# A change to a kernel

A Trainium2 kernel in raw Bass. Each change is traced through the code before it is run; then its result is given, and at the end why.

## The inputs

From the reference program:

~~~python
D_MODEL = 1024
BATCH = 1
SEQ = 1024
DEPTH = 1
DEC_BATCH = 1
DEC_SEQ = 32
PAST_LEN = 128
CHUNK = 64
Q_BLOCK = 128
T_BLOCK = 256
N_MEM = 256
EPS = 1e-6
NEG_INF = -1e30
MLA_HEADS = 8
MLA_Q_LORA = 384
MLA_KV_LORA = 256
MLA_NOPE = 64
MLA_ROPE = 32
MLA_V = 64
ROPE_THETA = 10000.0
MLA_SCALE = (MLA_NOPE + MLA_ROPE) ** -0.5
DIFF_HEADS = 8
DIFF_DH = 32
DIFF_V = 2 * DIFF_DH
DIFF_SCALE = DIFF_DH ** -0.5
MEM_HEADS = 4
MEM_DH = 128
MEM_SCALE = MEM_DH ** -0.5
PEER_HEADS = 8
PEER_NKEYS = 128
PEER_EXPERTS = PEER_NKEYS * PEER_NKEYS
PEER_DKEY = 256
PEER_HALF = PEER_DKEY // 2
PEER_TOPK = 16
BR_A = MLA_HEADS * MLA_V
BR_B = DIFF_HEADS * DIFF_V
BR_M = MEM_HEADS * MEM_DH
IN_SIZES = (MLA_Q_LORA, MLA_KV_LORA, MLA_ROPE, DIFF_HEADS * 2 * DIFF_DH, DIFF_HEADS * 2 * DIFF_DH, BR_B, BR_M)
IN_WIDTH = MLA_Q_LORA + MLA_KV_LORA + MLA_ROPE + 3 * DIFF_HEADS * 2 * DIFF_DH + BR_M
kernel_name = "streaming_hybrid_mla_diffattn_peer_step"
~~~

The reference program's inputs, by name, type and shape:

~~~text
x_prompt: float32 [1, 1024, 1024]
x_sample: float32 [1, 32, 1024]
cache_mla_ckv: float32 [1, 1, 128, 256]
cache_mla_krope: float32 [1, 1, 128, 32]
cache_diff_k: float32 [1, 1, 128, 8, 64]
cache_diff_v: float32 [1, 1, 128, 8, 64]
cache_mem_k: float32 [1, 1, 256, 4, 128]
cache_mem_v: float32 [1, 1, 256, 4, 128]
mem_prompt: float32 [1, 256, 1024]
norm_mix: float32 [1, 1024]
w_in: float32 [1, 1024, 2720]
mla_q_norm: float32 [1, 384]
w_uq: float32 [1, 384, 768]
mla_kv_norm: float32 [1, 256]
w_uk: float32 [1, 256, 512]
w_uv: float32 [1, 256, 512]
diff_lq1: float32 [1, 32]
diff_lk1: float32 [1, 32]
diff_lq2: float32 [1, 32]
diff_lk2: float32 [1, 32]
diff_subln: float32 [1, 64]
norm_mem: float32 [1, 1024]
w_mem_kv: float32 [1, 1024, 1024]
w_br_a: float32 [1, 512, 1024]
w_br_b: float32 [1, 512, 1024]
w_br_m: float32 [1, 512, 1024]
w_gate: float32 [1, 1024, 3072]
b_gate: float32 [1, 3072]
w_o: float32 [1, 1024, 1024]
norm_ffn: float32 [1, 1024]
peer_wq: float32 [1, 1024, 2048]
peer_subkeys: float32 [1, 8, 2, 128, 128]
peer_u: float32 [1, 16384, 1024]
peer_v: float32 [1, 16384, 1024]
norm_final: float32 [1024]
~~~

## The kernel

This version passes the check below. Parts that the changes do not touch are left out, as marked.

~~~python
# ... lines 1 to 4 stand in the diff
from concourse import mybir
F32 = mybir.dt.float32
I32 = mybir.dt.int32
U32 = mybir.dt.uint32
ALU = mybir.AluOpType
ACT = mybir.ActivationFunctionType
AX = mybir.AxisListType.X
P = 128
D = 1024
DC = D // P
SEQ, DEC, PAST = 1024, 32, 128
TOK = SEQ + DEC
TILES = -(-TOK // P)
ROWS = TILES * P
PAD_ROWS = ROWS + 2 * P
CACHE = ROWS
KEYS = ROWS + PAST
MEM = 256
EPS = 1e-6
# ... lines 24 to 29 stand in the diff
MEM_HEADS, MDH = 4, 128
MLA_SCALE = QK ** -0.5
DIFF_SCALE = DDH ** -0.5
MEM_SCALE = MDH ** -0.5
CHUNK = 64
TOPK = 16
KEY_TILES = SEQ // P
SAMPLE = KEY_TILES
# ... lines 38 to 47 stand in the diff
HALF_BR = BR // 2
A_CHUNKS = [(Z_CQ, Q_LORA), (Z_KV, KV_LORA + ROPE)]
A_CHUNKS += [(lo + HALF_BR * i, HALF_BR) for lo in (Z_DQ, Z_MQ, Z_DK, Z_DV) for i in range(2)]
class Span:
    def __init__(self, i, tiles, place):
        self.i, self.tiles, self.nt, self.place = i, list(tiles), len(tiles), place
        self.sample = SAMPLE in tiles
        self.prompt = self.nt - self.sample
        self.rows = [min(P, TOK - t * P) for t in tiles]
        self.lo, self.n, self.width = place * P, sum(self.rows), self.nt * P
        self.keys = (max(t for t in tiles if t < SAMPLE) + 1) * P
        self.cols = slice(self.lo, self.lo + self.width)
    def own(self, k):
        return slice(self.tiles[k] * P, (self.tiles[k] + 1) * P)
RUNS = ((0, 1), (2, 3, 4, SAMPLE), (5, 6, 7))
SPANS = [Span(i, run, sum(len(r) for r in RUNS[:i])) for i, run in enumerate(RUNS)]
ORDER = [t for run in RUNS for t in run]
STAGES = [(sp.i, name) for sp in SPANS for name in ("inputs", "memory", "attend", "merge", "out", "score")
          if name != "memory" or sp.i == 0]
# ... lines 67 to 72 stand in the diff
class InputsOrder:
    def __init__(self, sp):
        nt = sp.nt
# ... lines 76 to 84 left out
        at = self.units.index(("dk", 2 * nt - 1)) + 1
        self.units[at:at] = [("dkturn", i) for i in range(nt)]
        mm = [(name, i) for i in range(nt) for name in ("cq", "kv")]
        turn = [("h", 2 * i + j) for i in range(nt) for j in range(2)]
# ... lines 89 to 100 left out
        self.turn = {key: n for n, key in enumerate(turn)}
# ... lines 102 to 105 left out
        self.turns, self.mms = len(turn), len(mm)
# ... lines 107 to 114 left out
class AttendOrder:
    BLOCKS = 4
    def __init__(self, sp):
        self.nt, self.jobs, self.slots = sp.nt, [], []
        for g in range(PAIRS):
            for kind, heads in (("mla", 2), ("diff", 2), ("mem", 1)):
                for u in range(heads):
                    for t in sp.tiles:
                        keys = MEM if kind == "mem" else (t + 1) * P if t < KEY_TILES else SAMPLE_KEYS
                        self.jobs.append((g, kind, u, t, keys, len(self.slots)))
# ... lines 125 to 131 stand in the diff
                self.turn[j] = self.turns
                self.turns += self.groups(j)
# ... lines 134 to 142 left out
    def slots_of(self, j):
        return 2 if self.jobs[j][1] == "diff" else 1
A_OF = [InputsOrder(sp) for sp in SPANS]
C_OF = [AttendOrder(sp) for sp in SPANS]
UNITS = 2 * BRANCHES
D_UNITS = (DC // 2) * UNITS
# ... lines 149 to 155 stand in the diff
BLOCK = 2 * TOPK
V_LAG = 48
STEPS = U_SLOTS + V_LAG + 4
AHEAD = 1
GOAL = 24 + 4 * TOPK
QUADS = BLOCK // 4
GROUP = [(at, t, h) for at, t in enumerate(ORDER) for h in range(2 if t == SAMPLE else HEADS)]
FIRST = [next(n for n, g in enumerate(GROUP) if g[0] == at) for at in range(TILES)] + [GROUPS_ALL]
# ... lines 164 to 166 left out
    return next(sp for sp in SPANS if t in sp.tiles)
def tile_end(at):
    return FIRST[at + 1] * TOPK - 1 + V_LAG
class Kernel:
    def __init__(self, nc, ctx, a, s):
        self.nc, self.a, self.s, self.ctx = nc, a, s, ctx
        self.memory()
        self.semaphores()
# ... lines 175 to 181 stand in the diff
        self.ident = keep("ident", [P, P])
# ... lines 183 to 188 stand in the diff
        self.g_o, self.neg_lam = keep("g_o", [P, VD]), keep("neg_lam", [P, 1])
        self.lam_sum, self.lam_exp, self.subln = keep("lam_sum", [P, 2]), keep("lam_exp", [P, 2]), keep("subln", [P, VD])
        self.A, self.C, self.D, self.E, self.F = [], [], [], [], []
        with ExitStack() as ctx:
# ... lines 193 to 202 stand in the diff
                    self.A.append(self.inputs_memory(ctx, sp, sb))
            with ExitStack() as outer:
# ... lines 205 to 213 stand in the diff
                    self.E.append(self.out_memory(inner, sp, sb))
                with ExitStack() as inner:
                    self.F.append(self.score_memory(inner, sp, sb, first))
                self.E[-1]["h2T"] = self.F[-1]["h2T"] = h2T
        def psum(name, cols):
            return self.ctx.enter_context(nc.psum_tensor(name, [P, cols], F32))
        self.ps_s = [psum(f"scores{i}", D) for i in range(2)]
# ... lines 221 to 226 stand in the diff
        m["w_uq"] = sb(ctx, f"A_w_uq{i}", [P, Q_LORA // P, HEADS * QK])
        m["w_uk"], m["w_uv"] = (sb(ctx, f"A_w_{n}{i}", [P, KV_LORA // P, BR]) for n in ("uk", "uv"))
# ... lines 229 to 232 left out
        m["ms"], m["root"], m["rs"] = (sb(ctx, f"A_{n}{i}", [P, 3 * nt]) for n in ("ms", "root", "rs"))
# ... lines 234 to 242 left out
        m["flat"] = [sb(ctx, f"A_flat{i}_{k}", [P, 512]) for k in range(2)]
        m["q_sb"], m["k_sb"] = sb(ctx, f"A_q_sb{i}", [P, HEADS, QK]), sb(ctx, f"A_k_sb{i}", [P, HEADS, QK])
        m["kT"], m["qT"] = sb(ctx, f"A_kT{i}", [P, HEADS, P]), sb(ctx, f"A_qT{i}", [P, HEADS, P])
# ... lines 246 to 250 left out
        for name, shape in (("w_kv", [P, DC, 2 * BR]),
                            ("g_mem", [P, D]), ("cmk", [P, 2, BR]), ("cdk", [P, BR]), ("ckv", [P, KV_LORA]), ("ckr", [P, ROPE]),
                            ("sub", [P, 2 * HEADS, P]), ("mem", [P, 2, D]), ("mn", [P, 2, D]), ("ms", [P, 2]), ("root", [P, 2]),
                            ("rs", [P, 2]), ("memT", [P, 2, DC, P]), ("ckvT", [P, KV_LORA]), ("cmkT", [P, MEM_HEADS, MEM]),
                            ("mkT", [P, MEM_HEADS, MEM]), ("cdkT", [P, 4, P]), ("subT", [P, 2 * HEADS, P]), ("k_sb", [P, HEADS, QK]),
                            ("v_sb", [P, BR]), ("kT", [P, HEADS, P]), ("mk", [P, 2, BR]), ("mv", [P, 2, BR])):
            m[name] = sb(ctx, f"B_{name}", shape)
        return m
    def attend_memory(self, ctx, sp, sb):
# ... lines 260 to 266 stand in the diff
        m["q_diff"], m["k_diff"] = sb(ctx, f"C_q_diff{i}", [P, sp.width]), sb(ctx, f"C_k_diff{i}", [P, kw])
# ... lines 268 to 270 left out
        top = max(sp.keys, MEM)
        m["probs"] = [sb(ctx, f"C_probs{i}_{k}", [P, top]) for k in range(6)]
# ... lines 273 to 298 stand in the diff
        m["w_q"] = [first[0], sb(ctx, f"F_w_q{i}_1", [P, DC, QUERY])]
        m["skT"] = [first[1][:, 0:2, 0:P], sb(ctx, f"F_skT{i}_1", [P, 2, P])]
        m["qT"] = [sb(ctx, f"F_qT{i}_{k}", [P, 2, sp.n]) for k in range(2)]
# ... lines 302 to 327 left out
        self.ms, self.root, self.rs = keep("G_ms", [P, 1]), keep("G_root", [P, 1]), keep("G_rs", [P, 1])
    def semaphores(self):
        nc = self.nc
        def sem(name):
# ... lines 332 to 337 stand in the diff
            sem(n) for n in ("iota_done", "dist_done", "dist_cut", "lam_summed", "lam_exped"))
        self.a_x, self.a_w, self.a_up, self.a_g = two("a_x"), two("a_w"), sem("a_up"), sem("a_g")
        self.a_squares, self.a_roots, self.a_normed = sem("a_squares"), sem("a_roots"), sem("a_normed")
# ... lines 341 to 344 left out
        self.a_k_out, self.a_q_out, self.a_dkT_out = sem("a_k_out"), sem("a_q_out"), sem("a_dkT_out")
# ... lines 346 to 349 left out
        self.b_keys, self.b_stored = sem("b_keys"), sem("b_stored")
        self.c_mla, self.c_vmla, self.c_diff, self.c_mem = two("c_mla"), sem("c_vmla"), sem("c_diff"), sem("c_mem")
# ... lines 352 to 359 stand in the diff
            sem(n) for n in ("e_projected", "e_added", "e_squares", "e_roots"))
        self.e_normed, self.e_turned, self.e_turn_out = sem("e_normed"), sem("e_turned"), sem("e_turn_out")
# ... lines 362 to 379 left out
        self.c_slot0 = sums([len(o.slots) for o in C_OF])
        self.c_job0 = sums([len(o.jobs) for o in C_OF])
        self.c_mix0 = sums([o.mixed[-1] for o in C_OF])
        self.c_turn0 = sums([o.turns for o in C_OF])
# ... lines 384 to 393 left out
        for sp in SPANS:
# ... lines 395 to 409 left out
        for sp in SPANS:
# ... lines 411 to 429 left out
        for _ in dense:
# ... lines 431 to 435 left out
        for _ in steps:
# ... lines 437 to 439 left out
        for sp in SPANS:
# ... lines 441 to 448 left out
        at = AT[i, name]
# ... lines 450 to 456 left out
    def pool(self, pool):
# ... lines 458 to 461 left out
        pool.affine_select(out=ident[:, :], in_=ident[:, :], compare_op=ALU.not_equal, fill=1.0, base=0,
                           pattern=[[-1, P]], channel_multiplier=1).then_inc(self.made, 1)
# ... lines 464 to 470 left out
        pool.iota(steps, pattern=[[1, D]], base=P - D, channel_multiplier=-1).then_inc(self.iota_done, 1)
# ... lines 472 to 477 stand in the diff
        for k in range(U_SLOTS + V_LAG):
# ... lines 479 to 487 left out
            if v >= 0:
# ... lines 489 to 491 left out
                if v >= SLOTS_G and v % 4 == 0:
# ... lines 493 to 498 stand in the diff
    def load_x(self, eng, sp, t):
# ... lines 500 to 502 left out
    def load_w_in(self, eng, sp, c):
        lo, n = A_CHUNKS[c]
# ... lines 505 to 515 left out
    def inputs_sp(self, eng, sp):
        m, o, a, s, i, nt = self.A[sp.i], A_OF[sp.i], self.a, self.s, sp.i, sp.nt
# ... lines 518 to 536 left out
        eng.wait_ge(self.a_turn_out, self.a_turn0[i] + 2 * nt)
# ... lines 538 to 543 stand in the diff
            n = o.mm[key]
            eng.wait_ge(self.a_act, self.a_act0[i] + o.taken[n])
        for name, u in o.units:
            own = sp.own(u // 2 if name in ("dk", "dv") else u % nt)
# ... lines 548 to 551 left out
            elif name == "ups":
                taken(("v", u))
# ... lines 554 to 562 stand in the diff
                eng.dma_start(s[name + "T"][u, :, sp.cols], m["flat"][k % 2][:, 0:sp.width]).then_inc(self.a_flat_out[k % 2], 16)
# ... lines 564 to 572 left out
            else:
                turned(("dkT", u))
# ... lines 575 to 580 stand in the diff
        eng.wait_ge(self.a_k_out, 16 * done)
        eng.wait_ge(self.a_q_out, 16 * done)
# ... lines 583 to 587 left out
        m, o, i, nt = self.A[sp.i], A_OF[sp.i], sp.i, sp.nt
# ... lines 589 to 670 left out
    def inputs_act(self, act, sp):
        m, o, i, nt = self.A[sp.i], A_OF[sp.i], sp.i, sp.nt
# ... lines 673 to 688 left out
        def take(key, dst, width, scale=1.0):
            n = o.mm[key]
            act.wait_ge(self.a_mm, self.a_mm0[i] + n + 1)
            src = self.ps_m[n % 4][:, 0:width]
            if len(dst.shape) == 3:
                src = src.rearrange("p (h d) -> p h d", d=dst.shape[2])
            act.activation(dst, src, ACT.Copy, scale=scale).then_inc(self.a_act, 1)
# ... lines 696 to 703 left out
        for name, u in o.units:
# ... lines 705 to 721 left out
            elif name in ("dq", "mq"):
# ... lines 723 to 729 stand in the diff
                    act.wait_ge(self.a_row_out, 32 * done0 + 16 * nt)
# ... lines 731 to 738 left out
        m, o, i, nt = self.A[sp.i], A_OF[sp.i], sp.i, sp.nt
# ... lines 740 to 754 left out
            dve.scalar_tensor_tensor(out=xn[:, :], in0=x[:, :], scalar=m["rs"][:, t:t + 1], in1=m["g_mix"][:, :],
                                     op0=ALU.mult, op1=ALU.mult).then_inc(self.a_normed, 1)
# ... lines 757 to 799 left out
                dve.scalar_tensor_tensor(out=kv[:, 0:KV_LORA], in0=kv[:, 0:KV_LORA], scalar=m["rs"][:, 2 * nt + u:2 * nt + u + 1],
                                         in1=self.g_kv[:, :], op0=ALU.mult, op1=ALU.mult)
# ... lines 802 to 832 left out
    def memory_sp(self, eng, sp):
# ... lines 834 to 836 left out
        cache = slice(CACHE, CACHE + PAST)
        eng.wait_ge(self.b_turn_out, 3)
        eng.dma_start(s["mkT"][1].rearrange("h p n -> p h n"), m["cmkT"][:, :, :]).then_inc(self.b_stored, 16)
        eng.dma_start(s["dkT"].rearrange("c p n -> p c n")[:, :, cache], m["cdkT"][:, :, :]).then_inc(self.b_stored, 16)
# ... lines 841 to 847 stand in the diff
        eng.wait_ge(self.b_turn_out, 16)
        eng.dma_start(s["mkT"][0].rearrange("h p n -> p h n"), m["mkT"][:, :, :]).then_inc(self.b_stored, 16)
# ... lines 850 to 856 left out
        def turn(blocks, top=P):
# ... lines 858 to 908 left out
        def copy(dst, width, top=P):
# ... lines 910 to 931 left out
    def memory_dve(self, dve, sp):
# ... lines 933 to 954 left out
            dve.tensor_copy(dst, self.ps_m[(n + 1) % 4]).then_inc(self.b_mm_out, 1)
        dve.drain().then_inc(self.dve_left, 1)
        yield
    def banks(self, sp):
        if sp.i:
            return [self.ps_t[:, :]], [self.ps_o[:, :]]
        return [self.ps_t[:, :], self.ps_y[:, 0:512]], [self.ps_o[:, :], self.ps_y[:, 512:D]]
    def attend_sp(self, eng, sp):
        m, o, a, s, i = self.C[sp.i], C_OF[sp.i], self.a, self.s, sp.i
        self.open_stage(eng, i, "attend")
        def tiles(src):
            return src.rearrange("(t p) n -> p t n", p=P)
        def load_keys(buf, top, src, c, signal):
            parts = [(0, 0, sp.keys)] + [(sp.keys, CACHE, PAST), (sp.keys + PAST, SEQ, DEC)] * sp.sample
            for lo, src_lo, n in parts:
                eng.dma_start(buf[0:top, lo:lo + n], src[c, :, src_lo:src_lo + n]).then_inc(signal, 16)
        def load_values(buf, rows, cache, g, signal):
            cols = slice(g * P, (g + 1) * P)
# ... lines 973 to 979 left out
        for g in range(PAIRS):
            done = self.c_job0[i] + (g - 1) * o.n
# ... lines 982 to 989 stand in the diff
            if g:
                eng.wait_ge(self.c_weighed, done + o.last["diff"] + 1)
# ... lines 992 to 997 left out
            for k, v in enumerate((s["mv"], a["cache_mem_v"])[0:o.mems]):
                eng.dma_start(m["k_mem"][:, k, :], s["mkT"][k, g, :, :]).then_inc(self.c_mem, 16)
                eng.dma_start(m["v_mem"][:, k, :, :], tiles(v)[:, :, g * P:(g + 1) * P]).then_inc(self.c_mem, 16)
# ... lines 1001 to 1014 stand in the diff
            if at < 0:
# ... lines 1016 to 1020 left out
        def scores(j):
            g, kind, u, t, keys, slot = jobs[j]
# ... lines 1023 to 1030 left out
            lo = 0 if t < SAMPLE else sp.keys
            for k in range(o.slots_of(j)):
                free_slot(slot + k)
            for c in range(0, keys, 512):
# ... lines 1035 to 1041 stand in the diff
                    else:
                        lhs, rhs = m["q_mem"][:, q], m["k_mem"][:, int(t == SAMPLE), :]
# ... lines 1044 to 1061 left out
        def weigh(j):
            g, kind, u, t, keys, _ = jobs[j]
# ... lines 1064 to 1070 stand in the diff
                if kind == "mem":
                    v = m["v_mem"][:, int(t == SAMPLE), b, :]
# ... lines 1073 to 1079 stand in the diff
            at = o.o_turn[g]
            for kind in ("mla", "diff", "mem"):
# ... lines 1082 to 1106 left out
            yield
# ... lines 1108 to 1117 stand in the diff
            act.wait_ge(self.c_maxed, self.c_job0[i] + j + 1)
            for k in range(o.slots_of(j)):
                col, at = 2 * (j % 4) + k, slot + k
# ... lines 1121 to 1126 stand in the diff
            if j >= 2:
                act.wait_ge(self.c_weighed, self.c_job0[i] + j - 1)
            for n, c in enumerate(range(0, keys, o.BLOCKS * P)):
                act.wait_ge(self.c_turned, self.c_turn0[i] + o.turn[j] + n + 1)
                full = min(keys, c + o.BLOCKS * P) // P * P - c
                src = ps_t[(o.turn[j] + n) % banks]
                if full:
                    last = act.activation(m["pT"][j % 2][:, c:c + full], src[:, 0:full], ACT.Copy)
                if (keys - c) % P and keys - c < o.BLOCKS * P:
# ... lines 1136 to 1158 stand in the diff
            if j + 2 < len(jobs):
                exp(j + 2)
            k = j - o.last["diff"] - 2
            if k >= 0 and k % o.n == 0:
                act.wait_ge(self.c_squares, PAIRS * i + k // o.n + 1)
                act.activation(m["o_root"][:, :], m["o_ms"][:, :], ACT.Sqrt).then_inc(self.c_roots, 1)
# ... lines 1165 to 1228 stand in the diff
            dve.drain()
            dve.tensor_scalar(m["o_ms"][:, :], o_rs[:, :], 1.0 / VD, EPS, ALU.mult, ALU.add).then_inc(self.c_squares, 1)
        def norm_o(g):
# ... lines 1232 to 1234 left out
            n = 2 * nt
# ... lines 1236 to 1264 stand in the diff
    def merge_sp(self, eng, sp):
# ... lines 1266 to 1278 stand in the diff
        m, a, cols = self.D[sp.i], self.a, slice(2 * P * g, 2 * P * (g + 1))
# ... lines 1280 to 1285 left out
    def merge_pe(self, pe, sp):
# ... lines 1287 to 1289 left out
        for unit in range(D_UNITS):
# ... lines 1291 to 1298 left out
                pe.wait_ge(self.d_gated, D_UNITS * i + unit - 1)
# ... lines 1300 to 1306 stand in the diff
            yield
# ... lines 1308 to 1338 left out
    def load_w_o(self, eng, m, chunks):
        for c in chunks:
            eng.dma_start(m["w_o"][c][:, :], self.a["w_o"][c * P:(c + 1) * P, :]).then_inc(self.e_w[c], 16)
# ... lines 1342 to 1348 stand in the diff
            r = sp.rows[t]
            own = slice(sp.tiles[t] * P, sp.tiles[t] * P + r)
# ... lines 1351 to 1365 left out
        m, i, nt = self.E[sp.i], sp.i, sp.nt
# ... lines 1367 to 1395 left out
        m, i, nt = self.E[sp.i], sp.i, sp.nt
# ... lines 1397 to 1408 left out
        m, i, nt = self.E[sp.i], sp.i, sp.nt
# ... lines 1410 to 1427 left out
            dve.scalar_tensor_tensor(out=h2[0:r, :], in0=x1[0:r, :], scalar=m["rs"][0:r, p:p + 1], in1=m["g_ffn"][0:r, :],
                                     op0=ALU.mult, op1=ALU.mult).then_inc(self.e_normed, 1)
# ... lines 1430 to 1432 left out
        m, s, i, nt = self.F[sp.i], self.s, sp.i, sp.nt
# ... lines 1434 to 1461 left out
        m, i, nt, n = self.F[sp.i], sp.i, sp.nt, sp.n
# ... lines 1463 to 1488 left out
        m, i, nt, n = self.F[sp.i], sp.i, sp.nt, sp.n
# ... lines 1490 to 1500 left out
        m, i, nt = self.F[sp.i], sp.i, sp.nt
# ... lines 1502 to 1515 left out
        flat, flat_rest = (b[:, :, :].rearrange("p a b -> p (a b)") for b in (self.cand, self.cand_rest))
# ... lines 1517 to 1575 left out
        cols = slice(TOPK * (n % 2), TOPK * (n % 2 + 1))
# ... lines 1577 to 1639 left out
        _, t, h = GROUP[m]
        sp = span_of(t)
        per = 16 * (1 + sp.sample)
        last = 4 * h + 3 if t == SAMPLE else h
# ... lines 1644 to 1650 left out
        sp = span_of(t)
# ... lines 1652 to 1669 left out
        for lo, row in self.rows_of(t):
# ... lines 1671 to 1673 left out
        for lo, row in self.rows_of(ORDER[at]):
# ... lines 1675 to 1680 left out
        z, first = self.zw[b % 2], 4 if GROUP[2 * b][1] == SAMPLE else 0
# ... lines 1682 to 1686 left out
        src = self.wT[b % 2][:, :].rearrange("p (g i) -> p g i", i=QUADS)
# ... lines 1688 to 1725 left out
        for _ in range(AHEAD):
# ... lines 1727 to 1732 left out
    def weigh_rows(self, pe, quad):
        b, i = divmod(quad, QUADS)
        at = GROUP[2 * b][0]
        first, last_of = 2 * b == FIRST[at] and i == 0, 2 * b + 2 == FIRST[at + 1] and i == QUADS - 1
# ... lines 1737 to 1743 left out
        for half in range(2):
            cols = slice(512 * half, 512 * (half + 1))
            for c in range(4):
                lo = (c * QUADS + i) * 32
# ... lines 1748 to 1750 left out
def idle(eng, n):
    for _ in range(n):
# ... lines 1753 to 1761 stand in the diff
        k = Kernel(nc, ctx, a, s)
        block = ctx.enter_context(nc.Block())
        @block.gpsimd
        def _(pool):
            k.pool(pool)
        @block.sync
        def _(sp):
# ... lines 1769 to 1786 left out
    inv = (1.0 / (np.float32(10000.0) ** (np.arange(half, dtype=np.float32) / np.float32(half)))).astype(np.float32)
# ... lines 1788 to 1794 left out
    def take(name, array):
        arrays[f"in_{name}"] = array
        a[name] = nc.dram_tensor(f"in_{name}", array.shape, F32, kind="ExternalInput").ap()
# ... lines 1798 to 1815 left out
    outs = {name: nc.dram_tensor(f"out_{name}", shape, F32, kind="ExternalOutput").ap() for name, shape in
            (("y", (P + TOK, D)), ("ckv", (ROWS, KV_LORA)), ("krope", (ROWS, ROPE)), ("dk", (ROWS, BR)), ("dv", (ROWS, BR)),
             ("mk", (MEM, BR)), ("mv", (MEM, BR)))}
# ... lines 1819 to 1829 left out
~~~

## The check

Each version is built for the chip and then run in the instruction-level simulator with its race detector on. The run must end, and the outputs must be finite and agree with the reference within bounds. A version can fail by a data race, a semaphore race, a deadlock, NaN or inf, wrong values, a read of memory that it has not written, or a refusal by the build. The simulator fills memory that was never written with NaN and refuses most reads of bytes that still belong to an earlier tile. The race detector takes semaphore waits and drains, with what follows from them, as order. Queue order serves between TensorE's matmuls and transposes, except in the row-tile case below; on another engine it does not order a compute instruction's write after an earlier compute instruction's read, whatever the distance. It also counts as data races, when nothing orders them, two engines on one PSUM bank and 32-partition quadrant, reads included; two matmuls from different row tiles of one tiling mode into one bank and quadrant; and two Pool instructions in which different Q7 cores both read or both write the same 16 partitions, the cores being counted from each operand's start partition. A wait on an engine's compute instruction covers its earlier compute instructions. Most reads of SBUF or PSUM bytes last written under another tensor's name are refused, padding included.

## Change 1, to the kernel above

~~~diff
--- before.py
+++ after.py
@@ -1,4 +1,5 @@
 import itertools
+import math
 from contextlib import ExitStack
 import numpy as np
 import concourse.bass as bass
@@ -24,6 +25,7 @@
 HEADS = 8
 NOPE, ROPE, VD = 64, 32, 64
 QK = NOPE + ROPE
+MASKED = QK + SEQ // P
 Q_LORA, KV_LORA = 384, 256
 BR = 512
 DDH = 32
@@ -38,10 +40,10 @@
 SAMPLE_KEYS = PAST + DEC
 LAM_INIT = 0.8 - 0.6
 PAIRS = HEADS // 2
-ALIBI_STEP = 2.0 ** (-8.0 * 2 / HEADS)
 BRANCHES = 3
 QUERY = 2 * P
 LOWEST = -3.0e38
+HIGHEST = 3.0e38
 Z_CQ, Z_KV = 0, Q_LORA
 Z_DQ = Q_LORA + KV_LORA + ROPE
 Z_DK, Z_DV, Z_MQ = Z_DQ + BR, Z_DQ + 2 * BR, Z_DQ + 3 * BR
@@ -67,6 +69,8 @@
 AT = {stage: i for i, stage in enumerate(STAGES)}
 def sums(counts):
     return [sum(counts[:i]) for i in range(len(counts))]
+def slope(h):
+    return 2.0 ** (-8.0 * (h + 1) / HEADS)
 def reach(eng, sem, value, base=0):
     if value > 0:
         eng.wait_ge(sem, base + value)
@@ -125,7 +129,8 @@
                         self.slots += [kind] * (2 if kind == "diff" else 1)
         self.n = len(self.jobs) // PAIRS
         self.last = {k: max(i for i, j in enumerate(self.jobs[:self.n]) if j[1] == k) for k in ("mla", "diff", "mem")}
-        self.o_groups = -(-sp.nt // self.BLOCKS)
+        self.o_groups = 1
+        assert sp.nt <= self.BLOCKS
         self.turn, self.o_turn, self.turns = {}, {}, 0
         for j in range(len(self.jobs) + 2):
             if j < len(self.jobs):
@@ -149,7 +154,6 @@
 O_WIDTH = {"mla": VD, "diff": VD, "mem": MDH}
 W_O_HEAD = 3
 W_O_EARLY = 416
-BELOW_W_O = 23400
 SLOTS_G = 8
 GROUPS_ALL = KEY_TILES * HEADS + 2
 U_SLOTS = GROUPS_ALL * TOPK
@@ -175,7 +179,11 @@
         self.counts()
     def memory(self):
         nc = self.nc
+        self.top = 0
         def sb(ctx, name, shape, dt=F32):
+            n = math.prod(shape[1:])
+            self.top += n
+            ctx.callback(self.leave, n)
             return ctx.enter_context(nc.sbuf_tensor(name, shape, dt))
         def keep(name, shape, dt=F32):
             return sb(self.ctx, name, shape, dt)
@@ -183,6 +191,7 @@
         self.masks = keep("masks", [P, 8])
         self.ranks = keep("ranks", [P, TOPK])
         self.dist = keep("dist", [P, D])
+        self.q_scale = keep("q_scale", [P, PAIRS])
         self.cs = keep("cs", [P, TILES, ROPE])
         self.g_q, self.g_kv = keep("g_q", [P, Q_LORA]), keep("g_kv", [P, KV_LORA])
         self.b_gate = keep("b_gate", [P, BRANCHES, DC])
@@ -193,10 +202,9 @@
             self.A.append(self.inputs_memory(ctx, SPANS[0], sb))
             self.lam_in, self.lam_junk = sb(ctx, "lam_in", [P, 4, DDH]), sb(ctx, "lam_junk", [P, 2, DDH])
             self.B = self.memory_memory(ctx, sb)
+            self.k_mask = self.B["subT"][0:KEY_TILES, :, :].rearrange("p b n -> p (b n)")[:, 0:KEYS]
+            self.q_mask = self.B["memT"][0:KEY_TILES, :, :, :].rearrange("p k c n -> p (k c n)")[:, 0:ROWS]
         self.experts_memory(keep)
-        with ExitStack() as ctx:
-            sb(ctx, "below_w_o", [P, BELOW_W_O])
-            self.w_o_head = [sb(ctx, f"E_w_o_head{k}", [P, D]) for k in range(W_O_HEAD)]
         for sp in SPANS:
             if sp.i:
                 with ExitStack() as ctx:
@@ -205,9 +213,11 @@
                 first = sb(outer, f"DF_w{sp.i}", [P, DC, 2 * P]), sb(outer, f"DF_w_br{sp.i}", [P, 4, 2 * P])
                 with ExitStack() as ctx:
                     self.C.append(self.attend_memory(ctx, sp, sb))
+                    above_attend = self.top
                 mergedT = sb(outer, f"mergedT{sp.i}", [P, DC, sp.n])
                 with ExitStack() as inner:
-                    self.D.append(self.merge_memory(inner, sp, sb, first))
+                    self.D.append(self.merge_memory(inner, sp, sb, first, above_attend))
+                    self.C[-1]["oT"] = self.D[-1]["oT"]
                 self.D[-1]["mergedT"] = mergedT
                 h2T = sb(outer, f"h2T{sp.i}", [P, DC, sp.n])
                 with ExitStack() as inner:
@@ -221,6 +231,11 @@
         self.ps_t, self.ps_o, self.ps_y = psum("turn", 512), psum("o", 512), psum("y_sum", D)
         self.ps_m = [self.ps_s[i // 2][:, 512 * (i % 2):512 * (i % 2 + 1)] for i in range(4)]
         self.ps_2 = [self.ps_t[:, :], self.ps_o[:, :]]
+    def leave(self, n):
+        self.top -= n
+    def pad(self, ctx, name, top, sb):
+        if top > self.top:
+            sb(ctx, name, [P, top - self.top])
     def inputs_memory(self, ctx, sp, sb):
         m, i, nt = {}, sp.i, sp.nt
         m["hT"] = sb(ctx, f"A_hT{i}", [P, DC, sp.width])
@@ -260,7 +275,6 @@
         m, i, nt = {}, sp.i, sp.nt
         kw = sp.keys + (SAMPLE_KEYS if sp.sample else 0)
         vt = sp.keys // P + (2 if sp.sample else 0)
-        m["bias"] = [sb(ctx, f"C_bias{i}_{u}", [P, D]) for u in range(2)]
         m["q_mla"] = [sb(ctx, f"C_q_mla{i}_{u}", [P, sp.width]) for u in range(2)]
         m["k_mla"] = [sb(ctx, f"C_k_mla{i}_{u}", [P, kw]) for u in range(2)]
         m["v_mla"] = sb(ctx, f"C_v_mla{i}", [P, vt, P])
@@ -273,26 +287,33 @@
         m["pT"] = [sb(ctx, f"C_pT{i}_{k}", [P, max(top, 2 * P)]) for k in range(2)]
         m["o"] = {k: sb(ctx, f"C_o_{k}{i}", [P, nt, P]) for k in ("mla", "diff", "mem")}
         m["o_sq"] = sb(ctx, f"C_o_sq{i}", [P, nt * 2, VD])
-        m["oT"] = {k: sb(ctx, f"C_oT_{k}{i}", [P, nt, P]) for k in ("mla", "diff", "mem")}
         m["o_ms"], m["o_root"], m["o_rs"] = (sb(ctx, f"C_{n}{i}", [P, 2 * nt]) for n in ("o_ms", "o_root", "o_rs"))
-        for n in ("top", "ntop", "sums", "inv", "coef"):
+        for n in ("ntop", "sums", "inv", "coef"):
             m[n] = sb(ctx, f"C_{n}{i}", [P, 8])
         return m
-    def merge_memory(self, ctx, sp, sb, first):
+    def merge_memory(self, ctx, sp, sb, first, above_attend):
         m, i = {}, sp.i
-        m["hT"], m["oT"] = sb(ctx, f"D_hT{i}", [P, DC, sp.n]), sb(ctx, f"D_oT{i}", [P, BRANCHES * 4, sp.n])
+        m["hT"] = sb(ctx, f"D_hT{i}", [P, DC, sp.n])
         m["w_gate"] = [first[0]] + [sb(ctx, f"D_w_gate{i}_{b}", [P, DC, 2 * P]) for b in range(1, BRANCHES)]
         m["w_br"] = [first[1]] + [sb(ctx, f"D_w_br{i}_{b}", [P, 4, 2 * P]) for b in range(1, BRANCHES)]
         m["gate"] = [sb(ctx, f"D_gate{i}_{k}", [P, sp.n]) for k in range(2)]
         m["part"], m["acc"] = sb(ctx, f"D_part{i}", [P, sp.n]), [sb(ctx, f"D_acc{i}_{k}", [P, sp.n]) for k in range(2)]
+        m["w_o_at"] = self.top
+        m["w_o"] = [sb(ctx, f"DE_w_o{i}_{c}", [P, D]) for c in range(W_O_HEAD if sp.n <= W_O_EARLY else 0)]
+        self.pad(ctx, f"D_below_oT{i}", above_attend, sb)
+        m["oT"] = sb(ctx, f"CD_oT{i}", [P, BRANCHES * 4, sp.n])
         return m
     def out_memory(self, ctx, sp, sb):
         m, i = {}, sp.i
-        m["w_o"] = self.w_o_head + [sb(ctx, f"E_w_o{i}_{c}", [P, D]) for c in range(W_O_HEAD, DC)]
+        head, at = self.D[i]["w_o"], self.D[i]["w_o_at"]
+        m["w_o"] = head + [sb(ctx, f"E_w_o{i}_{c}", [P, D]) for c in range(len(head), DC)]
         m["g_ffn"] = sb(ctx, f"E_g_ffn{i}", [P, D])
+        m["ms"], m["root"], m["rs"] = (sb(ctx, f"E_{n}{i}", [P, 2]) for n in ("ms", "root", "rs"))
+        if head:
+            assert self.top <= at, (self.top, at)
+            self.pad(ctx, f"E_over_w_o{i}", at + len(head) * D, sb)
         for n in ("x1", "h2"):
             m[n] = [sb(ctx, f"E_{n}{i}_{k}", [P, D]) for k in range(2)]
-        m["ms"], m["root"], m["rs"] = (sb(ctx, f"E_{n}{i}", [P, 2]) for n in ("ms", "root", "rs"))
         return m
     def score_memory(self, ctx, sp, sb, first):
         m, i = {}, sp.i
@@ -332,6 +353,8 @@
             return nc.alloc_semaphore(name=name)
         def two(name):
             return [sem(f"{name}{i}") for i in range(2)]
+        self.q_scaled, self.masks_zeroed, self.masks_cut, self.masks_out = (
+            sem(n) for n in ("q_scaled", "masks_zeroed", "masks_cut", "masks_out"))
         self.made, self.consts_in, self.opened = sem("made"), sem("consts_in"), sem("opened")
         self.pe_left, self.act_left, self.dve_left = sem("pe_left"), sem("act_left"), sem("dve_left")
         self.iota_done, self.dist_done, self.dist_cut, self.lam_summed, self.lam_exped = (
@@ -352,8 +375,8 @@
         self.c_scored, self.c_maxed, self.c_shifted, self.c_exped = (sem(n) for n in ("c_scored", "c_maxed", "c_shifted", "c_exped"))
         self.c_mixed, self.c_turned, self.c_turn_out = sem("c_mixed"), sem("c_turned"), sem("c_turn_out")
         self.c_weighed, self.c_taken = sem("c_weighed"), sem("c_taken")
-        self.c_squares, self.c_roots, self.c_normed, self.c_oT_out = (sem(n) for n in ("c_squares", "c_roots", "c_normed", "c_oT_out"))
-        self.d_h, self.d_o, self.d_w = sem("d_h"), sem("d_o"), [sem(f"d_w{b}") for b in range(BRANCHES)]
+        self.c_inverse, self.c_squares, self.c_roots, self.c_normed = (sem(n) for n in ("c_inverse", "c_squares", "c_roots", "c_normed"))
+        self.d_h, self.d_w = sem("d_h"), [sem(f"d_w{b}") for b in range(BRANCHES)]
         self.d_projected, self.d_opened, self.d_gated = sem("d_projected"), sem("d_opened"), sem("d_gated")
         self.e_w, self.e_g, self.e_x, self.e_out = [sem(f"e_w{c}") for c in range(DC)], sem("e_g"), two("e_x"), two("e_out")
         self.e_projected, self.e_added, self.e_squares, self.e_roots = (
@@ -472,6 +495,11 @@
         pool.wait_ge(self.iota_done, 1)
         pool.iota(self.ranks[:, :], pattern=[[1, TOPK]], base=0, channel_multiplier=0,
                   allow_small_or_imprecise_dtypes=True).then_inc(self.made, 1)
+        for u, top in ((1, P), (0, P // 2)):
+            for g in range(PAIRS):
+                pool.memset(self.q_scale[0:top, g:g + 1], -DIFF_SCALE / slope(2 * g + u)).then_inc(self.q_scaled, 1)
+            pool.wait_ge(self.q_scaled, PAIRS * (2 - u))
+        self.chunk_masks(pool)
         self.enter(pool, 0, "merge")
         for z in self.zw:
             pool.memset(z[:, :], 0.0).then_inc(self.zeroed, 1)
@@ -493,6 +521,20 @@
                     pool.wait_ge(self.weighed, (v - SLOTS_G) // 4 + 1)
                 j = QUADS * (m % 4) + m // 4
                 self.gather(pool, self.v_rows[v % SLOTS_G], self.a["peer_v"], self.idxT[b % 3][:, j:j + 1], self.v_in[v % SLOTS_G])
+    def chunk_masks(self, pool):
+        pool.memset(self.k_mask, -1e30).then_inc(self.masks_zeroed, 1)
+        pool.memset(self.q_mask, 0.0).then_inc(self.masks_zeroed, 1)
+        pool.wait_ge(self.masks_zeroed, 2)
+        pool.affine_select(out=self.k_mask, in_=self.k_mask, compare_op=ALU.is_ge, fill=0.0, base=-CHUNK,
+                           pattern=[[1, KEYS]], channel_multiplier=-P).then_inc(self.masks_cut, 1)
+        pool.wait_ge(self.masks_cut, 1)
+        pool.affine_select(out=self.k_mask, in_=self.k_mask, compare_op=ALU.is_ge, fill=0.0, base=P - 1,
+                           pattern=[[-1, KEYS]], channel_multiplier=P).then_inc(self.masks_cut, 1)
+        for at, t in enumerate(ORDER):
+            if t < KEY_TILES:
+                rows = self.q_mask[:, at * P:at * P + CHUNK]
+                pool.affine_select(out=rows, in_=rows, compare_op=ALU.not_equal, fill=1.0, base=-t,
+                                   pattern=[[0, CHUNK]], channel_multiplier=1).then_inc(self.masks_cut, 1)
     def gather(self, pool, buf, table, rows, signal):
         pool.indirect_dma_start(out=buf[:, :], out_offset=None, in_=table,
                                 in_offset=bass.IndirectOffsetOnAxis(ap=rows, axis=0)).then_inc(signal, 16)
@@ -538,6 +580,10 @@
         eng.dma_start(s["hT"].rearrange("c p n -> p c n")[:, :, sp.cols], m["hT"][:, :, :]).then_inc(self.a_h_out, 16)
         if i == 0:
             self.memory_loads(eng)
+            eng.wait_ge(self.masks_cut, 2 + KEY_TILES)
+            for h in range(HEADS):
+                eng.dma_start(s["kT"][h, QK:MASKED, :], self.k_mask).then_inc(self.masks_out, 16)
+                eng.dma_start(s["qT"][h, QK:MASKED, :], self.q_mask).then_inc(self.masks_out, 16)
         def turned(key):
             eng.wait_ge(self.a_turn_out, self.a_turn0[i] + o.turn[key] + 1)
         def taken(key):
@@ -554,9 +600,9 @@
                 eng.dma_start(s["vm"][own, :], m["v_sb"][:, :]).then_inc(self.a_v_out, 16)
             elif name == "heads":
                 turned(("kT", 2 * u + 1))
-                eng.dma_start(s["kT"].rearrange("c p n -> p c n")[:, :, own], m["kT"][0:QK, :, :]).then_inc(self.a_k_out, 16)
+                eng.dma_start(s["kT"].rearrange("c p n -> p c n")[0:QK, :, own], m["kT"][0:QK, :, :]).then_inc(self.a_k_out, 16)
                 turned(("qT", 2 * u + 1))
-                eng.dma_start(s["qT"].rearrange("c p n -> p c n")[:, :, sp.lo + u * P:sp.lo + (u + 1) * P], m["qT"][0:QK, :, :]).then_inc(self.a_q_out, 16)
+                eng.dma_start(s["qT"].rearrange("c p n -> p c n")[0:QK, :, sp.lo + u * P:sp.lo + (u + 1) * P], m["qT"][0:QK, :, :]).then_inc(self.a_q_out, 16)
             elif name in ("dq", "mq"):
                 taken((name, u))
                 k = (4 if name == "mq" else 0) + u
@@ -575,6 +621,8 @@
                 eng.dma_start(s["dkT"].rearrange("c p n -> p c n")[:, :, own], m["dkT"][:, :, :]).then_inc(self.a_dkT_out, 16)
             yield
         done = self.nt0[i] + nt
+        if i == 0:
+            eng.wait_ge(self.masks_out, 32 * HEADS)
         eng.wait_ge(self.a_h_out, 16 * (i + 1))
         eng.wait_ge(self.a_kv_out, 32 * done)
         eng.wait_ge(self.a_v_out, 16 * done)
@@ -723,7 +771,9 @@
                 k = (4 if name == "mq" else 0) + u
                 if k >= 2:
                     act.wait_ge(self.a_flat_out[k % 2], 64 * i + 16 * (k // 2))
-                take((name, u), m["flat"][k % 2][:, 0:sp.width], sp.width, DIFF_SCALE if name == "dq" else MEM_SCALE)
+                if name == "dq" and i == 0 and u == 0:
+                    act.wait_ge(self.q_scaled, 2 * PAIRS)
+                take((name, u), m["flat"][k % 2][:, 0:sp.width], sp.width, self.q_scale[:, u:u + 1] if name == "dq" else MEM_SCALE)
             elif name in ("dk", "dv"):
                 t, half = divmod(u, 2)
                 if name == "dv" and half == 0:
@@ -841,7 +891,7 @@
         eng.wait_ge(self.b_mm_out, 2)
         eng.dma_start(s["vm"][cache, :], m["v_sb"][:, :]).then_inc(self.b_stored, 16)
         eng.wait_ge(self.b_turn_out, 14)
-        eng.dma_start(s["kT"].rearrange("c p n -> p c n")[:, :, cache], m["kT"][0:QK, :, :]).then_inc(self.b_stored, 16)
+        eng.dma_start(s["kT"].rearrange("c p n -> p c n")[0:QK, :, cache], m["kT"][0:QK, :, :]).then_inc(self.b_stored, 16)
         eng.wait_ge(self.b_mm_out, 6)
         eng.dma_start(s["mk"].rearrange(two, p=P), m["mk"][:, :, :]).then_inc(self.b_stored, 16)
         eng.dma_start(s["mv"].rearrange(two, p=P), m["mv"][:, :, :]).then_inc(self.b_stored, 16)
@@ -982,8 +1032,8 @@
             for u in range(2):
                 if g:
                     scored(g - 1, u)
-                eng.dma_start(m["q_mla"][u][0:QK, :], s["qT"][2 * g + u, :, sp.cols]).then_inc(self.c_mla[u], 16)
-                load_keys(m["k_mla"][u], QK, s["kT"], 2 * g + u, self.c_mla[u])
+                eng.dma_start(m["q_mla"][u][0:MASKED, :], s["qT"][2 * g + u, :, sp.cols]).then_inc(self.c_mla[u], 16)
+                load_keys(m["k_mla"][u], MASKED, s["kT"], 2 * g + u, self.c_mla[u])
             if g:
                 eng.wait_ge(self.c_weighed, done + o.last["mla"] + 1)
             load_values(m["v_mla"], s["vm"], s["vm"][CACHE:CACHE + PAST, :], g, self.c_vmla)
@@ -1001,14 +1051,13 @@
             for _ in range(2 * o.n):
                 yield
         self.load_merge(eng, sp, 0, 0)
-        eng.wait_ge(self.c_oT_out, 48 * PAIRS * (i + 1))
         yield
         yield
     def attend_pe(self, pe, sp):
         m, o, i, nt = self.C[sp.i], C_OF[sp.i], sp.i, sp.nt
         ident, jobs = self.ident, o.jobs
         ps_t, ps_o = self.banks(sp)
-        banks = len(ps_t)
+        banks, outs = len(ps_t), len(ps_o)
         self.enter(pe, i, "attend")
         def free_slot(at):
             at -= 2
@@ -1035,7 +1084,7 @@
                 n = min(512, keys - c)
                 for k in range(o.slots_of(j)):
                     if kind == "mla":
-                        lhs, rhs = m["q_mla"][u][0:QK, q], m["k_mla"][u][0:QK, lo + c:lo + c + n]
+                        lhs, rhs = m["q_mla"][u][0:MASKED, q], m["k_mla"][u][0:MASKED, lo + c:lo + c + n]
                     elif kind == "diff":
                         part = slice(DDH * (2 * u + k), DDH * (2 * u + k + 1))
                         lhs, rhs = m["q_diff"][part, q], m["k_diff"][part, lo + c:lo + c + n]
@@ -1064,7 +1113,7 @@
             if j % o.n == 0:
                 pe.wait_ge(self.c_vmla, self.c_vmla0[i] + (g + 1) * o.k_in)
             pe.wait_ge(self.c_turn_out, self.c_turn0[i] + o.turn[j] + o.groups(j))
-            reach(pe, self.c_taken, j - banks + 1, self.c_job0[i])
+            reach(pe, self.c_taken, j - outs + 1, self.c_job0[i])
             blocks = -(-keys // P)
             for b in range(blocks):
                 w = min(P, keys - b * P)
@@ -1073,7 +1122,7 @@
                 else:
                     tile = b if t < SAMPLE else sp.keys // P + b
                     v = m["v_" + kind][0:w, tile, VD * u:VD * (u + 1)]
-                last = pe.matmul(ps_o[j % banks][:, 0:O_WIDTH[kind]], m["pT"][j % 2][0:w, b * P:(b + 1) * P], v,
+                last = pe.matmul(ps_o[j % outs][:, 0:O_WIDTH[kind]], m["pT"][j % 2][0:w, b * P:(b + 1) * P], v,
                                  start=(b == 0), stop=(b == blocks - 1))
             last.then_inc(self.c_weighed, 1)
         def turn_o(g):
@@ -1108,10 +1157,10 @@
         turn_o(PAIRS - 1)
         pe.drain().then_inc(self.pe_left, 1)
     def attend_act(self, act, sp):
-        m, o, i, s, nt = self.C[sp.i], C_OF[sp.i], sp.i, self.s, sp.nt
+        m, o, i = self.C[sp.i], C_OF[sp.i], sp.i
         jobs = o.jobs
-        ps_t, _ = self.banks(sp)
-        banks = len(ps_t)
+        ps_t, ps_o = self.banks(sp)
+        banks, outs = len(ps_t), len(ps_o)
         self.enter(act, i, "attend")
         def exp(j):
             _, kind, _, _, keys, slot = jobs[j]
@@ -1121,6 +1170,7 @@
                 probs = m["probs"][at % 6]
                 src = probs if kind == "diff" else self.ps_s[at % 2]
                 act.activation(probs[:, 0:keys], src[:, 0:keys], ACT.Exp, bias=m["ntop"][:, col:col + 1],
+                               scale=-1.0 if kind == "diff" else 1.0,
                                accum_out=m["sums"][:, col:col + 1]).then_inc(self.c_exped, 1)
         def copy(j):
             keys = jobs[j][4]
@@ -1136,23 +1186,25 @@
                     w = (keys - c) % P
                     last = act.activation(m["pT"][j % 2][0:w, c + full:c + full + P], src[0:w, full:full + P], ACT.Copy)
                 last.then_inc(self.c_turn_out, 1)
+        def take_o(j):
+            g, kind, u, t, _, _ = jobs[j]
+            if g and j % o.n == 0:
+                act.wait_ge(self.c_turned, self.c_turn0[i] + o.o_turn[g - 1] + 3 * o.o_groups)
+            act.wait_ge(self.c_weighed, self.c_job0[i] + j + 1)
+            act.wait_ge(self.c_inverse, self.c_job0[i] + j + 1)
+            col, lo, w = 2 * (j % 4), 0 if kind == "mem" else VD * u, O_WIDTH[kind]
+            act.activation(m["o"][kind][:, sp.tiles.index(t), lo:lo + w], ps_o[j % outs][:, 0:w], ACT.Copy,
+                           scale=m["inv"][:, col:col + 1]).then_inc(self.c_taken, 1)
         def copy_o(g):
-            if g:
-                act.wait_ge(self.c_oT_out, 48 * (PAIRS * i + g))
             at = o.o_turn[g]
             for n, kind in enumerate(("mla", "diff", "mem")):
-                for c in range(o.o_groups):
-                    act.wait_ge(self.c_turned, self.c_turn0[i] + at + 1)
-                    k = min(o.BLOCKS, nt - o.BLOCKS * c)
-                    act.activation(m["oT"][kind][:, o.BLOCKS * c:o.BLOCKS * c + k, :].rearrange("p t n -> p (t n)"),
-                                   ps_t[at % banks][:, 0:k * P], ACT.Copy).then_inc(self.c_turn_out, 1)
-                    at += 1
-                act.wait_ge(self.c_turn_out, self.c_turn0[i] + at)
-                act.dma_start(s["oT"][g + PAIRS * n, :, sp.cols],
-                              m["oT"][kind][:, :, :].rearrange("p t n -> p (t n)")).then_inc(self.c_oT_out, 16)
+                act.wait_ge(self.c_turned, self.c_turn0[i] + at + n + 1)
+                act.activation(m["oT"][:, g + PAIRS * n, :], ps_t[(at + n) % banks][:, 0:sp.n], ACT.Copy).then_inc(self.c_turn_out, 1)
         exp(0)
         exp(1)
         for j in range(len(jobs) + 1):
+            if j >= 2:
+                take_o(j - 2)
             if j < len(jobs):
                 copy(j)
             yield
@@ -1165,64 +1217,46 @@
             if j % o.n == 1 and j > o.n:
                 copy_o(j // o.n - 1)
             yield
+        take_o(len(jobs) - 1)
         copy_o(PAIRS - 1)
         act.drain().then_inc(self.act_left, 1)
     def attend_dve(self, dve, sp):
         m, o, i, nt = self.C[sp.i], C_OF[sp.i], sp.i, sp.nt
         jobs = o.jobs
-        _, ps_o = self.banks(sp)
-        banks = len(ps_o)
         self.enter(dve, i, "attend")
         def maximum(j):
-            _, kind, u, t, keys, slot = jobs[j]
+            g, kind, u, t, keys, slot = jobs[j]
             col = 2 * (j % 4)
             dve.wait_ge(self.c_scored, self.c_slot0[i] + slot + 1)
             if kind == "diff":
+                lo = D - P - t * P if t < KEY_TILES else D - P - PAST
                 for k in range(2):
                     if k:
                         dve.wait_ge(self.c_scored, self.c_slot0[i] + slot + 2)
-                    lo = D - P - t * P if t < KEY_TILES else D - P - PAST
                     dve.tensor_tensor_reduce(out=m["probs"][(slot + k) % 6][:, 0:keys], in0=self.ps_s[(slot + k) % 2][:, 0:keys],
-                                             in1=m["bias"][u][:, lo:lo + keys], scale=1.0, scalar=-3.0e38,
-                                             op0=ALU.add, op1=ALU.max, accum_out=m["top"][:, col + k:col + k + 1]).then_inc(self.c_shifted, 1)
-                dve.drain()
-                dve.tensor_scalar(m["ntop"][:, col:col + 2], m["top"][:, col:col + 2], -1.0, None, ALU.mult).then_inc(self.c_maxed, 1)
+                                             in1=self.dist[:, lo:lo + keys], scale=slope(2 * g + u), scalar=HIGHEST,
+                                             op0=ALU.add, op1=ALU.min, accum_out=m["ntop"][:, col + k:col + k + 1]).then_inc(self.c_shifted, 1)
+                dve.drain().then_inc(self.c_maxed, 1)
                 return
-            src = self.ps_s[slot % 2]
-            if kind == "mla" and t < KEY_TILES:
-                dve.memset(src[0:CHUNK, keys - CHUNK:keys], -1e30)
-                dve.drain()
-            dve.tensor_reduce(m["ntop"][:, col:col + 1], src[:, 0:keys], AX, ALU.max, negate=True).then_inc(self.c_maxed, 1)
+            dve.tensor_reduce(m["ntop"][:, col:col + 1], self.ps_s[slot % 2][:, 0:keys], AX, ALU.max, negate=True).then_inc(self.c_maxed, 1)
         def mix(j):
             _, kind, _, _, keys, slot = jobs[j]
+            col, n = 2 * (j % 4), o.slots_of(j)
+            dve.wait_ge(self.c_exped, self.c_slot0[i] + slot + n)
+            dve.reciprocal(m["inv"][:, col:col + n], m["sums"][:, col:col + n]).then_inc(self.c_inverse, 1)
             if kind != "diff":
                 return
-            col = 2 * (j % 4)
             first, second = m["probs"][slot % 6], m["probs"][(slot + 1) % 6]
-            dve.wait_ge(self.c_exped, self.c_slot0[i] + slot + 2)
-            dve.reciprocal(m["inv"][:, col:col + 2], m["sums"][:, col:col + 2])
             dve.drain()
             dve.tensor_scalar(m["coef"][:, col:col + 1], m["inv"][:, col + 1:col + 2], m["sums"][:, col:col + 1],
                               self.neg_lam[:, 0:1], ALU.mult, ALU.mult)
             dve.drain()
             dve.scalar_tensor_tensor(out=first[:, 0:keys], in0=second[:, 0:keys], scalar=m["coef"][:, col:col + 1],
                                      in1=first[:, 0:keys], op0=ALU.mult, op1=ALU.add).then_inc(self.c_mixed, 1)
-        def take_o(j):
-            g, kind, u, t, _, _ = jobs[j]
-            col = 2 * (j % 4)
-            if g and j % o.n == 0:
-                dve.wait_ge(self.c_turned, self.c_turn0[i] + o.o_turn[g - 1] + 3 * o.o_groups)
-            dve.wait_ge(self.c_weighed, self.c_job0[i] + j + 1)
-            if kind != "diff":
-                dve.reciprocal(m["inv"][:, col:col + 1], m["sums"][:, col:col + 1])
-                dve.drain()
-            lo = 0 if kind == "mem" else VD * u
-            dve.tensor_scalar(m["o"][kind][:, sp.tiles.index(t), lo:lo + O_WIDTH[kind]], ps_o[j % banks][:, 0:O_WIDTH[kind]],
-                              m["inv"][:, col:col + 1], None, ALU.mult).then_inc(self.c_taken, 1)
         heads_view = m["o"]["diff"][:, :, :].rearrange("p t (u v) -> p (t u) v", v=VD)
         o_sq, o_rs = m["o_sq"], m["o_rs"]
-        def square_o():
-            dve.drain()
+        def square_o(g):
+            dve.wait_ge(self.c_taken, self.c_job0[i] + g * o.n + o.last["diff"] + 1)
             dve.tensor_tensor(o_sq[:, :, :], heads_view, heads_view, ALU.mult)
             dve.drain()
             dve.tensor_reduce(o_rs[:, :], o_sq[:, :, :], AX, ALU.add)
@@ -1236,29 +1270,21 @@
             dve.tensor_tensor(o_sq[:, :, :], heads_view, o_rs[:, :].unsqueeze(2).to_broadcast([P, n, VD]), ALU.mult)
             dve.drain()
             dve.tensor_tensor(heads_view, o_sq[:, :, :], self.g_o[:, :].unsqueeze(1).to_broadcast([P, n, VD]), ALU.mult).then_inc(self.c_normed, 1)
-        for u in range(2):
-            dve.tensor_scalar(m["bias"][u][:, :], self.dist[:, :], -(2.0 ** (-8.0 * (u + 1) / HEADS)), None, ALU.mult)
-        dve.drain()
         maximum(0)
         maximum(1)
+        mix(0)
         for j in range(len(jobs) + 1):
             if j + 1 < len(jobs):
                 mix(j + 1)
-            if j >= 2:
-                take_o(j - 2)
             k = j - o.last["diff"] - 2
             if k >= 0 and k % o.n == 0:
-                square_o()
+                square_o(k // o.n)
             if k >= 1 and (k - 1) % o.n == 0:
                 norm_o((k - 1) // o.n)
-            if k >= -1 and (k + 1) % o.n == 0:
-                for u in range(2):
-                    dve.tensor_scalar(m["bias"][u][:, :], m["bias"][u][:, :], ALIBI_STEP, None, ALU.mult)
             yield
             if j + 2 < len(jobs):
                 maximum(j + 2)
             yield
-        take_o(len(jobs) - 1)
         if o.last["diff"] + 2 == o.n:
             norm_o(PAIRS - 1)
         dve.drain().then_inc(self.dve_left, 1)
@@ -1266,13 +1292,12 @@
         m, s, i = self.D[sp.i], self.s, sp.i
         self.open_stage(eng, i, "merge")
         eng.dma_start(m["hT"][:, :, :], s["hT"].rearrange("c p n -> p c n")[:, :, sp.lo:sp.lo + sp.n]).then_inc(self.d_h, 16)
-        eng.dma_start(m["oT"][:, :, :], s["oT"].rearrange("c p n -> p c n")[:, :, sp.lo:sp.lo + sp.n]).then_inc(self.d_o, 16)
         for g in range(DC // 2):
             for b in range(BRANCHES):
                 if g or b:
                     self.load_merge(eng, sp, g, b)
-                if g == 0 and b == BRANCHES - 1 and sp.n <= W_O_EARLY:
-                    self.load_w_o(eng, self.E[i], range(W_O_HEAD))
+                if g == 0 and b == BRANCHES - 1:
+                    self.load_w_o(eng, self.E[i], range(len(m["w_o"])))
                 yield
                 yield
     def load_merge(self, eng, sp, g, b):
@@ -1300,7 +1325,7 @@
             for c in range(DC):
                 pe.matmul(gates[:, 0:n], m["w_gate"][b][:, c, block], m["hT"][:, c, :], start=(c == 0), stop=(c == DC - 1))
             if unit == 0:
-                pe.wait_ge(self.d_o, 16 * (i + 1))
+                pe.wait_ge(self.c_turn_out, self.c_turn0[i] + C_OF[i].turns)
             for c in range(4):
                 last = pe.matmul(branch[:, 0:n], m["w_br"][b][:, c, block], m["oT"][:, 4 * b + c, :], start=(c == 0), stop=(c == 3))
             last.then_inc(self.d_projected, 1)
@@ -1342,7 +1367,7 @@
     def out_sp(self, eng, sp):
         m, a, s, i, nt = self.E[sp.i], self.a, self.s, sp.i, sp.nt
         self.open_stage(eng, i, "out")
-        self.load_w_o(eng, m, range(W_O_HEAD if sp.n <= W_O_EARLY else 0, DC))
+        self.load_w_o(eng, m, range(len(self.D[i]["w_o"]), DC))
         eng.dma_start(m["g_ffn"][:, :], a["norm_ffn"].to_broadcast([P, D])).then_inc(self.e_g, 16)
         def store(t):
             eng.wait_ge(self.e_normed, self.nt0[i] + t + 1)
@@ -1753,9 +1778,9 @@
         yield
 def build(nc, a, outs):
     s = dict(outs)
-    for name, shape in (("hT", (DC, P, ROWS)), ("vm", (KEYS, BR)), ("kT", (HEADS, QK, KEYS)), ("qT", (HEADS, QK, ROWS)),
+    for name, shape in (("hT", (DC, P, ROWS)), ("vm", (KEYS, BR)), ("kT", (HEADS, MASKED, KEYS)), ("qT", (HEADS, MASKED, ROWS)),
                         ("dkT", (4, P, KEYS)), ("dqT", (4, P, ROWS)), ("mqT", (MEM_HEADS, P, ROWS)),
-                        ("mkT", (2, MEM_HEADS, P, MEM)), ("oT", (3 * BR // P, P, ROWS)), ("skT", (2 * HEADS, P, P)),
+                        ("mkT", (2, MEM_HEADS, P, MEM)), ("skT", (2 * HEADS, P, P)),
                         ("x1", (ROWS, D)), ("h2", (ROWS, D)), ("sc", (66, P, 2 * P))):
         s[name] = nc.dram_tensor(f"scratch_{name}", shape, F32, kind="Internal").ap()
     with ExitStack() as ctx:
~~~

### Trace

1. Hunks, in order.
 - Constants: `MASKED` = 96+8 = 104, `HIGHEST`, `slope(h)` = 2^-(h+1); `ALIBI_STEP` and `BELOW_W_O` go.
 - `AttendOrder`: `o_groups = 1`, with an assert nt <= 4.
 - `memory`: a running `top`; keeps `q_scale` [P,4]; `k_mask`/`q_mask` are views of `subT`/`memT`; w_o head and oT move into the merge memory; C loses `bias`, `oT`, `top`.
 - Semaphores: adds `q_scaled`, `masks_zeroed`, `masks_cut`, `masks_out`, `c_inverse`; drops `c_oT_out`, `d_o`.
 - Pool: fills `q_scale` and the masks. SP: stores masks to kT/qT rows 96..103 and loads 104 rows.
 - ACT: dq scaled per partition; exp of diff with scale -1; `take_o` moves here; `copy_o` writes the merge oT directly.
 - DVE: diff min-reduce against `dist`; the mla memset goes; `mix` runs for every job; `take_o` leaves.
 - Merge and out: waits on `c_turn_out`; w_o head per span. Scratch shapes change, and DRAM oT goes.

2. Mask contents. The first select keeps -1e30 where n-64-128p >= 0, the second where 128p+127-n >= 0. Row p thus holds -1e30 on keys 128p+64..128p+127, zero elsewhere, cache columns 1152..1279 included. `q_mask` row t is 1 on the first 64 columns of t's place. For t=2 (place 2) queries 0..63 get -1e30 on keys 320..383, where the old memset hit `keys - CHUNK:keys` with keys=384. The sample columns stay zero. Products elsewhere are 0 or -0. Views: 2048 columns cover 1280 and 1152. Correct.

3. Mask ordering. Are the in-place Pool steps ordered? Memsets raise `masks_zeroed` to 2, waited; the first select is waited by `masks_cut` 1; the eight q selects touch disjoint columns. All start at partition 0, so the core split agrees. SP waits 2+8=10. Sixteen stores give 256 = `32 * HEADS`, waited before the inputs stage ends, hence before memory overwrites `subT`/`memT` and before attend loads kT/qT. How `enter` gates the memory stage is in left-out lines. The names match the tensors, so the renamed-bytes rule is met.

4. `q_scale`. u=1 writes 128 rows, waits 4; u=0 rewrites rows 0..63, waits 8. Chunk u of dq is pair g, with head halves at `DDH * (2 * u + k)`, so rows 0..63 are head 2g. ACT waits 8 at span 0's first dq. A [P,1] scale is an operand the Trainium skill gives ACTIVATE.

5. Diff arithmetic. Scores are -s/slope. With scale applied to the sum, x = slope*dist - s, its min is -max(s - slope*dist) = ntop, and exp(-x + ntop) is right. Slopes are powers of two, so scaling is exact. Would scale on another place break it? The printed code formerly used 1.0, so no line settles it; scaling the op0 result is the form the new code plainly relies on. HIGHEST is finite.

6. ntop/sums/inv columns, 2*(j%4). maximum(j+2) reuses job j-2's ntop: DVE has waited `c_exped` in mix(j-2). exp(j+2) rewrites sums of j-2: ACT waits `c_maxed` for j+2, which follows mix(j-2) on DVE. mix(j+1) rewrites inv of j-3: it waits exp(j+1), issued in ACT trip j-1 after take_o(j-3), so that wait covers the read. `c_inverse` counts one per job, mix(0) included.

7. Removed waits. DVE no longer waits `c_weighed` or drains in `take_o`. maximum(j+2) of a diff job may rewrite job j-1's probs, so an order is still needed. It comes through `c_scored` on PE, whose trip order is left out. square_o lost its leading drain: o_sq was last read by norm_o of the previous group, and each diff maximum and mix since has a drain. The o data comes from ACT, covered by `c_taken` of the last diff job. ACT rewriting `o` waits `c_turned` for the old group's three turns.

8. Deadlock? ACT trip j starts take_o(j-2), needing weighed(j-2); copy(j) just after already needs `job0 + j - 1`, the same. DVE square_o at trip j waits taken(j-2), issued by ACT before it needs maximum(j+2). With one ps_o bank, weigh(j) needs take_o(j-1) in ACT trip j+1, before copy(j+1). At a group edge, nt=2, n=10: take_o(9) in trip 11, copy_o(0) late in trip 11, take_o(10) in trip 12 needing turns already done. End: take_o(38) in trip 40, take_o(39) after, then copy_o. No cycle on the printed lines.

9. Layout. DF weights are 3072. Attend sizes above it, with the left-out key/value buffers estimated, are about 6k, 14.5k and 17k floats for spans 0, 1, 2. Merge below oT: n=256 gives 2048+2048+6144+1280+3072=14592; n=416 gives 17952; n=384 gives 17280 against roughly 17458. So oT sits above C: with no pad for n=256 and n=416, and for n=384 by a pad of 178 floats. A larger C would be padded. oT is 12n, top 3072+17952+4992=26016, under the former 23400+3072=26472, so space is no worse.

10. w_o head. All n <= 416, so three chunks load in merge. E's lower part is 6150 floats after h2T, which equals hT in size; merge has 6144+5n >= 7424 there, so the assert holds. x1/h2 come after the pad. E's 8-byte tensors can only push the pad higher.

11. oT handover. Turns are n <= 416 columns of one 512-column bank; copy_o writes sp.n. merge_pe waits `c_turn0 + turns`, the count of all ACT copies. PE turn_o's own waits on `o` are left out; if they rest on `c_taken` and `c_normed`, the engine swap keeps them.

12. Remaining operands: K=104 starts at partition 0, the same full row tile as 96. ps_o is read by ACT only after `c_weighed` and rewritten after `c_taken`, so no bank is shared at once. Scratch rows 96..103 are written over all columns.

13. Weighing: no fault stands. The riskiest new access is ACT's write of oT during attend, closed by its place above C and by `pe.wait_ge(self.c_turn_out, ...)`. Residual doubt lies in left-out PE waits and the scale semantics. The forecast is a pass.

Verdict before the run: it passes the check (chance of passing: 77 in 100).

### Result

The version passed the check. It also gave the right result on a Trainium2 chip.

## Why change 1 passed

A near version failed with a data race:

~~~text
PsumBankConflict: PSUM bank conflict (core 0): PE WRITE(o) and the earlier Activation READ(o) both use PSUM bank 5, partitions 0-31, and nothing orders them: the earlier instruction is Activation instruction #71 and engine PE is only synchronized with Activation instructions through #70.
Prior Instruction I-18571 : ACT Activation wait:S[c_inverse]>=1 out=[dt.float32@C_o_mla0_set:[[256, 128], [1, 64]]] in=[dt.float32@o_set:[[512, 128], [1, 64]], 0, dt.float32@C_inv0_set:[[8, 128], [1, 1]], 0] func=ActivationFunctionType.Copy  update:S[c_taken]++1
[cut]
~~~

From that version to this one:

~~~diff
--- before.py
+++ after.py
@@ -1007,6 +1007,7 @@
         yield
     def banks(self, sp):
-        turn = [self.ps_t[:, :]] if sp.i else [self.ps_t[:, :], self.ps_y[:, 0:512], self.ps_y[:, 512:D]]
-        return turn, [self.ps_o[:, k * P:(k + 1) * P] for k in range(4)]
+        if sp.i:
+            return [self.ps_t[:, :]], [self.ps_o[:, :]]
+        return [self.ps_t[:, :], self.ps_y[:, 0:512]], [self.ps_o[:, :], self.ps_y[:, 512:D]]
     def attend_sp(self, eng, sp):
         m, o, a, s, i = self.C[sp.i], C_OF[sp.i], self.a, self.s, sp.i
~~~

The change makes ACT the reader of the weighted sums: `act.activation(m["o"][kind]..., ps_o[j % outs][:, 0:w], ...)`, while PE writes the next job's sum. The easiest break is PE writing a bank that ACT is still reading.

It holds because every entry of `ps_o` from `banks` is a bank of its own: `[self.ps_o[:, :], self.ps_y[:, 512:D]]` in span 0, one bank later. `reach(pe, self.c_taken, j - outs + 1, self.c_job0[i])` then frees exactly the bank about to be written. With `outs` 2, job 2 waits for one `take_o` before returning to job 0's bank, and job 1 goes to the other bank.

The near version returned four `P`-column slices of `self.ps_o`, all in one 512-column bank. With `outs` 4, jobs 1 to 3 have no `c_taken` wait. ACT #71 waits `S[c_inverse]>=1` and writes `C_o_mla0`, so it is `take_o(0)`. The conflicting PE write is likely job 1's; the message gives no job. PE was ordered only through #70.

The rule, in the check and in the Trainium skill's PSUM page, goes by bank and 32-partition quadrant, not by columns. That page also has such overlaps raise an error on the chip; no chip run of the near version is shown.

The trace in hindsight. The forecast was right. Step 12 decided this place: "rewritten after `c_taken`, so no bank is shared at once". That is true, but it did not count `outs` or name the two separate banks of span 0. Step 8 treated only "one ps_o bank", and step 13 named the `oT` write as riskiest.

Step 11's "n <= 416 columns" is what `copy_o` takes; the turn's own width stands in left-out lines, and the removed copy read `k * P`, 512 in span 1, which one bank still holds. Recounting gives 10 and 256 in step 3, 14592, 17952, 17280 and 26016 in step 9, and 7424 against 6150 in step 10.

Step 5's scale placement was left open, and the pass settles it for the values. Steps 3, 7 and 11 rested on left-out waits, and step 9 on estimated attend buffers; the run shows no fault there.

To carry over. When a PSUM read moves to another engine or output buffers are rotated, count distinct banks, not column slices, and check that the writer's wait, here `j - outs + 1`, reaches the last reader of that bank.
